# A change to a kernel

A Trainium2 kernel in raw Bass. Each change is traced through the code before it is run; then its result is given, and at the end why.

## The inputs

From the reference program:

~~~python
D_MODEL = 1024
BATCH = 1
SEQ = 512
DEPTH = 1
CHUNK = 64
GMLP_BLOCK = 128
GMLP_GROUPS = 8
GMLP_WIDTH = D_MODEL
GMLP_GROUP_WIDTH = GMLP_WIDTH // GMLP_GROUPS
HEAD_DIM = 64
N_HEADS = D_MODEL // HEAD_DIM
N_KV_HEADS = 4
WINDOW = 128
WINDOW_CHUNKS = WINDOW // CHUNK
ATTN_WIDTH = N_HEADS * HEAD_DIM
KV_WIDTH = N_KV_HEADS * HEAD_DIM
IN_SPLITS = (GMLP_WIDTH, GMLP_WIDTH, ATTN_WIDTH, KV_WIDTH, KV_WIDTH, D_MODEL, D_MODEL)
IN_WIDTH = sum(IN_SPLITS)
N_GROUPS = 4
EXPERTS_PER_GROUP = 8
N_EXPERTS = N_GROUPS * EXPERTS_PER_GROUP
TOP_K = 2
D_EXPERT = D_MODEL // 2
EPS = 1e-6
NEG_INF = -1e30
kernel_name = "hybrid_gmlp_swa_hmoe_block"
_drawn_inputs = setup_inputs
def setup_inputs(seed: int = 0) -> dict:
    key = jax.random.key(seed)
    ks = jax.random.split(key, 24)
    f32 = jnp.float32
    L = DEPTH
    def nrm(k, shape, scale):
        return jax.random.normal(k, shape, f32) * scale
    return {
        "x": nrm(ks[0], (BATCH, SEQ, D_MODEL), 1.0),
        "norm_mix_g": 1.0 + nrm(ks[1], (L, D_MODEL), 0.02),
        "w_in": nrm(ks[2], (L, D_MODEL, IN_WIDTH), D_MODEL ** -0.5),
        "gate_bias": nrm(ks[3], (L, 2 * D_MODEL), 0.1),
        "gmlp_ln_g": 1.0 + nrm(ks[4], (L, GMLP_WIDTH), 0.02),
        "gmlp_ln_b": nrm(ks[5], (L, GMLP_WIDTH), 0.02),
        "gmlp_w_s": nrm(ks[6], (L, GMLP_GROUPS, GMLP_BLOCK, GMLP_BLOCK), 0.5 * GMLP_BLOCK ** -0.5),
        "gmlp_b_s": 1.0 + nrm(ks[7], (L, GMLP_GROUPS, GMLP_BLOCK), 0.1),
        "attn_sinks": nrm(ks[8], (L, N_HEADS), 0.5),
        "w_branch_a": nrm(ks[9], (L, GMLP_WIDTH, D_MODEL), GMLP_WIDTH ** -0.5),
        "w_branch_b": nrm(ks[10], (L, ATTN_WIDTH, D_MODEL), ATTN_WIDTH ** -0.5),
        "w_out": nrm(ks[11], (L, D_MODEL, D_MODEL), D_MODEL ** -0.5),
        "norm_ffn_g": 1.0 + nrm(ks[12], (L, D_MODEL), 0.02),
        "w_router_group": nrm(ks[13], (L, D_MODEL, N_GROUPS), D_MODEL ** -0.5),
        "b_router_group": nrm(ks[14], (L, N_GROUPS), 0.01),
        "w_router_expert": nrm(ks[15], (L, D_MODEL, N_EXPERTS), D_MODEL ** -0.5),
        "b_router_expert": nrm(ks[16], (L, N_EXPERTS), 0.01),
        "w_gate": nrm(ks[17], (L, N_EXPERTS, D_MODEL, D_EXPERT), D_MODEL ** -0.5),
        "w_up": nrm(ks[18], (L, N_EXPERTS, D_MODEL, D_EXPERT), D_MODEL ** -0.5),
        "w_down": nrm(ks[19], (L, N_EXPERTS, D_EXPERT, D_MODEL), D_EXPERT ** -0.5),
        "norm_final_g": 1.0 + nrm(ks[20], (D_MODEL,), 0.02),
    }
def setup_inputs(seed=0):
    import zlib
    import numpy as np
    out = dict(_drawn_inputs(seed))
    spreads = {}
    factors = {'gmlp_ln_g': 3.913,
     'gmlp_ln_b': 4.912,
     'attn_sinks': 3.509,
     'b_router_group': 4.166,
     'b_router_expert': 3.314,
     'norm_final_g': 2.95}
    for name, (base, spread) in spreads.items():
        noise = np.random.default_rng([zlib.crc32(name.encode()), seed]).standard_normal(out[name].shape)
        drawn = base * np.exp(spread * noise) if base else spread * noise
        out[name] = __import__('jax').numpy.asarray(drawn.astype(out[name].dtype))
    for name, factor in factors.items():
        out[name] = (out[name] * factor).astype(out[name].dtype)
    return out
~~~

## The kernel

This version passes the check below. Parts that the changes do not touch are left out, as marked.

~~~python
from collections import namedtuple
from contextlib import ExitStack
import numpy as np
import concourse.bass as bass
from concourse import mybir
F32 = mybir.dt.float32
F32R = mybir.dt.float32r
BF16 = mybir.dt.bfloat16
F16 = mybir.dt.float16
I32 = mybir.dt.int32
ALU = mybir.AluOpType
ACT = mybir.ActivationFunctionType
AX = mybir.AxisListType
P = 128
# ... lines 15 to 19 left out
def build_block(nc, x, norm_mix_g, w_in, gate_bias, gmlp_ln_g, gmlp_ln_b, gmlp_w_s, gmlp_b_s,
                attn_sinks, w_branch_a, w_branch_b, w_out, norm_ffn_g, w_router_group,
                b_router_group, w_router_expert, b_router_expert, w_gate, w_up, w_down,
                norm_final_g, out):
    _, SEQ, D = x.shape
# ... lines 25 to 31 left out
    REP = H // KVH
# ... lines 33 to 36 left out
    DE = w_gate.shape[3]
    FT = DE // P
# ... lines 39 to 54 left out
    LAST = ITERS - 1
# ... lines 56 to 63 left out
    assert GROUPS == KT == 8 and TT == 4 and KVH == 4 and REP == 4 and HD == ROWS == 64 and FT == 4
    base = -(-nc.sbuf_base // 64) * 64
    def at(name, shape, dt, kb):
        return nc.alloc_sbuf_tensor_at(name, shape, dt, offset=base + int(kb * KB))
# ... lines 68 to 101 left out
    ident = at("ident", [P, P], F32, 218)
    small = at("small", [P, 220], F32, 218.5)
    R = [at(f"R{u}", [P, 8 * DE], F32, kb) for u, kb in enumerate((0, 32, 48, 64, 16, 80, 144, 160))]
# ... lines 105 to 110 left out
    first_down = [at(f"first_down{half}", [P, 4 * DE], F32, kb) for half, kb in enumerate((24, 136))]
# ... lines 112 to 119 left out
    packT = at("packT", [P, 2, KT, P], F32, 128)
    rows = at("rows", [P, KT * P], F32, 132)
    y_hi = at("y_hi", [P, D], F32R, 136)
    y_lo = at("y_lo", [P, D], F32R, 140)
    h_tok = at("h_tok", [P, TT, D], F32, 176)
    ffn_g = at("ffn_g", [P, D], F32, 192)
    w_router = at("w_router", [P, KT, NR], F32, 196)
    squares = at("squares", [P, 512], F32, 216)
    logits = at("logits", [P, TT, NR], F32, 198)
    b_router = at("b_router", [P, NR], F32, 198.5625)
    onehot = at("onehot", [P, TT, 2 * P], F32R, 192)
    onehotT = [at(f"onehotT{b}", [P, SEQ], F32R, kb) for b, kb in enumerate((196, 206))]
    silu_g = at("silu_g", [P, DE], F32, 200)
    actT = at("actT", [P, FT, P], F32, 200)
    act_rows = at("act_rows", [P, FT, P], F32, 202)
    sort_cmp = at("sort_cmp", [P, SORTED, SORTED], BF16, 194)
    order_cmp = at("order_cmp", [1, SORTED, SORTED], BF16, 194)
    weight_b = at("weight_b", [P, 2 * P], F32, 205)
    row_iota = at("row_iota", [P, 2 * P], F32, 213)
    weight_a = at("weight_a", [P, TT, 2 * P], F32, 214)
    final_g = at("final_g", [P, D], F32, 208)
    result = at("result", [P, TT, D], F32, 32)
    square_of = at("square_of", [P, 8, 512], F32, 0)
    taken = [0]
    def col(n):
        taken[0] += n
        assert taken[0] <= 220
        return small[:, taken[0] - n:taken[0]]
# ... lines 148 to 150 left out
    neg_max, sink_e, denom = ([col(REP) for _ in range(2)] for _ in range(3))
# ... lines 152 to 154 left out
    row_weight = [col(1) for _ in range(2)]
# ... lines 156 to 193 left out
    with ctx:
# ... lines 195 to 197 left out
        bank = low_banks + [by_side[:, side, :] for side in range(2)] + high_banks
        def sem(name):
            return ctx.enter_context(nc.semaphore(name))
        WIDE, TALL = 4, 8
# ... lines 202 to 284 left out
        Line = namedtuple("Line", "row_step onehot_ready pack_done pack_a pack_b gate_done up_done silu_ready rows_ready "
                          "rows_turned actT_ready y_left down_done y_hi_ready y_lo_ready weights_turned "
                          "row_weight_ready onehotT_ready spread_done h_added")
        main = Line(*(sem(name) for name in Line._fields))
# ... lines 289 to 300 left out
        gate_half_done, up_half_done, down_half_done = (sem(f"{name}_half_done") for name in ("gate", "up", "down"))
# ... lines 302 to 310 left out
            elif c < WO:
                if (c - GA) % 2 == 0:
                    eng.wait_ge(act_tile_done, 28 + (c - GA) + 2)
                else:
                    eng.wait_ge(dve_tile_done, (c - GA) + 1)
            elif c % 2 == 0:
                eng.wait_ge(half_used, 3 + (c - WO) // 2)
            else:
                eng.wait_ge(dve_tile_done, 16 + 4 * ((c - WO) // 2 + 1))
        PACK_BANKS = (2, 3, 7, 4)
        def packs_done(line, g):
# ... lines 322 to 327 stand in the diff
        def experts_of(i):
            return 4 if i in QUAD_ROUNDS else 2
        steps = [(i, m, a) for i in range(ITERS) for m in range(3) for a in range(experts_of(i) // 2)]
        step_at = {key: k for k, key in enumerate(steps)}
        STEPS_DONE = len(steps)
        LAST_STEPS = (STEPS_DONE - 2, STEPS_DONE - 1)
        FINAL_TOKENS = ((0, 1), (1, 2), (2, 4))
        LAST_PARTS = ((0, 2, 0, 2), (2, 4, 0, 1), (2, 3, 1, 2), (3, 4, 1, 2))
        assert STEPS_DONE % 4 == 0
# ... lines 337 to 343 stand in the diff
        def home(k, s):
            if (k, s) in ((NINTH_FROM, 1), (NINTH_TO, 0)):
                return ninth
            if NINTH_FROM < k < NINTH_TO:
                return R[(2 * k + s - 1) % 8]
            return R[0] if k == NINTH_FROM else R[1] if k == NINTH_TO else R[2 * slot_of(k) + s]
# ... lines 350 to 356 stand in the diff
                         (home(k, 0), home(k, 1))) for k in ks]
        def over_slot(j, q, m):
            slot = (3 * q + m) % 4
            return [Slot(over_slot_loaded[slot], 32 * (3 * j + (3 * q + m) // 4 + 1), (R[2 * slot], R[2 * slot + 1]))]
        STEPS = 2 * CHUNKS
        def step_of(n):
            return n // CHUNKS, n % CHUNKS
        block = ctx.enter_context(nc.Block())
        @block.sync
        def _(sp):
            def load_unit(c):
# ... lines 368 to 374 left out
            def load_part(k, s, w, e, c0, c1):
                part = slice(c0 * DE, c1 * DE)
                sp.dma_start(home(k, s)[:, part].rearrange("p (a n) -> p a n", a=1),
                             w[0, bass.ds(e, 1), :, :].rearrange("a (p c) n -> p a (c n)", p=P)[:, :, part]
                             ).then_inc(LOADED[k], 16)
            def load_step(slot, w, e0, e1, loaded=slot_loaded):
                for s, e in enumerate((e0, e1)):
# ... lines 382 to 413 left out
            sp.dma_start(hn_rows[0:1, :].rearrange("o (a n) -> (o a) n", n=HD), ident[HD:HD + D // HD, 0:HD]).then_inc(hn_stored, 16)
            wait_unit_used(sp, WO - 2)
            sp.dma_start(first_gate[:, :], flat(w_gate, 0)[:, 0:4 * DE]).then_inc(slot_loaded[0], 16)
            sp.dma_start(first_down[0][:, :], flat(w_down, 0)[:, 0:4 * DE]).then_inc(slot_loaded[2], 16)
            sp.dma_start(R[0][:, :], flat(w_up, 2)).then_inc(up_ahead, 16)
# ... lines 419 to 421 left out
            load_step(1, w_up, 0, 1)
            load_unit(UNITS - 1)
            sp.dma_start(R[1][:, 0:6 * DE], flat(w_gate, 1)[:, 0:6 * DE]).then_inc(slot_loaded[0], 16)
            sp.dma_start(gate_rest[:, :], flat(w_gate, 1)[:, 6 * DE:8 * DE]).then_inc(slot_loaded[0], 16)
# ... lines 426 to 428 left out
            sp.dma_start(R[7][:, 0:4 * DE], flat(w_gate, 3)[:, 0:4 * DE]).then_inc(slot_loaded[3], 16)
            sp.dma_start(ninth[:, 0:4 * DE], flat(w_up, 3)[:, 0:4 * DE]).then_inc(up_ahead, 16)
            sp.wait_ge(dve_tile_done, 24)
            sp.dma_start(R[7][:, 4 * DE:8 * DE], flat(w_gate, 3)[:, 4 * DE:8 * DE]).then_inc(slot_loaded[3], 16)
            sp.dma_start(ninth[:, 4 * DE:8 * DE], flat(w_up, 3)[:, 4 * DE:8 * DE]).then_inc(up_ahead, 16)
# ... lines 434 to 437 left out
            sp.dma_start(gate_tail[:, :], flat(w_gate, 0)[:, 6 * DE:8 * DE]).then_inc(slot_loaded[0], 16)
            sp.wait_ge(logits_done, TT)
            sp.dma_start(gate_sixth[:, :], flat(w_gate, 0)[:, 5 * DE:6 * DE]).then_inc(slot_loaded[0], 16)
            sp.dma_start(R[6][:, :], flat(w_gate, 2)).then_inc(slot_loaded[3], 16)
            sp.wait_ge(masks_ready, 1)
            sp.dma_start(gate_fifth[:, :], flat(w_gate, 0)[:, 4 * DE:5 * DE]).then_inc(slot_loaded[0], 16)
            sp.dma_start(first_down[1][:, :], flat(w_down, 0)[:, 4 * DE:8 * DE]).then_inc(spare_loaded, 16)
            def load_overflow():
                sp.wait_ge(routed, 1)
                n_over = sp.value_load(ov_count[0:1, 0:1], min_val=0, max_val=OV_TILES)
                with sp.If(n_over > 0):
                    with sp.Fori(0, OV_PAIRS // 4) as j:
                        for q in range(4):
# ... lines 451 to 454 left out
                            for m, w in enumerate((w_gate, w_up, w_down)):
                                load_step((3 * q + m) % 4, w, e0, e1, over_slot_loaded)
                    sp.wait_ge(over_pair_free, OV_PAIRS + 1)
            DONE = (main.gate_done, main.up_done, main.down_done)
            def ordered_expert(n):
                return sp.value_load(order[0:1, n:n + 1], min_val=0, max_val=NE - 1)
            def load_behind_gate(part, c0, c1):
                sp.wait_ge(gate_half_done, part + 1)
                load_part(5, 0, w_down, 2, c0, c1)
            load_behind_gate(0, *GATE_PARTS[0])
            sp.wait_ge(ordered, 1)
            quad = {1: ordered_expert(1)}
            load_part(6, 1, w_gate, quad[1], 0, 2)
            load_behind_gate(1, *GATE_PARTS[1])
            load_part(6, 1, w_gate, quad[1], 2, 4)
            load_behind_gate(2, *GATE_PARTS[2])
            quad[0] = ordered_expert(0)
            for n, (c0, c1) in enumerate(UP_PARTS):
                if c1 < KT:
                    sp.wait_ge(up_half_done, n + 1)
                else:
                    sp.wait_ge(main.up_done, 1)
# ... lines 477 to 490 stand in the diff
            sp.wait_ge(up_half_done, len(UP_PARTS) + 1)
            load_part(8, 1, w_up, quad[1], 0, 4)
            load_part(9, 0, w_up, quad[2], 0, 4)
# ... lines 494 to 506 stand in the diff
            sp.wait_ge(main.gate_done, 3)
            load_part(10, 1, w_down, quad[1], 4, 8)
            load_part(11, 0, w_down, quad[2], 4, 8)
            load_part(11, 1, w_down, quad[3], 4, 8)
            for i in range(OVER_AT, ITERS):
                n_e, r = experts_of(i), sum(experts_of(j) for j in range(FIXED // 2, i))
                if i == OVER_AT:
                    load_overflow()
                chosen = [ordered_expert(r + s) for s in range(n_e)]
                for m, w in enumerate((w_gate, w_up, w_down)):
                    for a in range(n_e // 2):
                        k = step_at[i, m, a]
                        i4, m4, _ = steps[k - 4]
# ... lines 520 to 525 left out
                        for part, (c0, c1, n0, n1) in enumerate(LAST_PARTS):
                            for s in range(4):
                                sp.dma_start(home(LAST_STEPS[s // 2], s % 2)[:, :]
                                             .rearrange("p (a c n) -> p a c n", a=1, c=FT)[:, :, c0:c1, n0 * 512:n1 * 512],
                                             w_down[0, bass.ds(chosen[s], 1), :, :]
                                             .rearrange("a (p c) n -> p a c n", p=P)[:, :, c0:c1, n0 * 512:n1 * 512]
# ... lines 532 to 538 left out
        def _(pool):
            pool.memset(ident[:, :], 0.0).then_inc(ident_made, 1)
            pool.wait_ge(ident_made, 1)
            pool.affine_select(out=ident[:, :], in_=ident[:, :], compare_op=ALU.not_equal, fill=1.0, base=0,
# ... lines 543 to 588 left out
        def _(pe):
            def idle_products(n):
                for _ in range(n):
                    pe.matmul(bank[3][:, 0:P], ident[:, :], ident[:, :], start=True, stop=True)
            def turn_x(pair):
                for t in (2 * pair, 2 * pair + 1):
                    pe.wait_ge(x_normed, t + 1)
                    for k in range(WIDE):
                        at_col = k // 2 * 2 * P + t % 2 * P
                        mm = pe.transpose(bank[4 + 2 * pair + k % 2][:, at_col:at_col + P], xn_tok[:, t, k * P:(k + 1) * P], ident[:, :])
# ... lines 599 to 605 left out
            pe.transpose(bank[0][:, 0:5 * KT], vec_rows[:, :], ident[0:5 * KT, 0:5 * KT]).then_inc(vecs_psum, 1)
# ... lines 607 to 612 left out
            def wide_unit(c, kh, xT_hi, xT_lo, done, before_last=None):
# ... lines 614 to 616 left out
                for t in range(TT):
# ... lines 618 to 623 left out
                    for k in range(WIDE):
# ... lines 625 to 633 left out
                        first, last = (kh == 0 and k == 0), (kh == 1 and k == WIDE - 1)
                        pe.matmul(dst, xT_hi[:, kk, ts], w_h[:, k, :], start=first, stop=False)
                        pe.matmul(dst, xT_hi[:, kk, ts], w_l[:, k, :], start=False, stop=False)
                        mm = pe.matmul(dst, xT_lo[:, kk, ts], w_h[:, k, :], start=False, stop=last)
# ... lines 638 to 641 left out
            def first_unit():
# ... lines 643 to 645 left out
                def turn_upper(k):
                    for t in range(TT):
                        mm = pe.transpose(bank[4 + k][:, t * P:(t + 1) * P], xn_tok[:, t, (WIDE + k) * P:(WIDE + k + 1) * P],
                                          ident[:, :])
# ... lines 650 to 685 left out
            def attention_slot(s):
# ... lines 687 to 714 left out
                if 2 <= s < STEPS + 2:
                    _, n = step_of(s - 2)
# ... lines 717 to 720 left out
                    for r in range(REP):
                        mm = pe.transpose(bank[5 + s % 2][0:P if n else HD, r * P:(r + 1) * P], probs[s % 2][:, r, keys], ident[:, :])
                    mm.then_inc(turned, 1)
            for c in range(ZV, Q):
# ... lines 725 to 728 left out
                if c == 1:
                    pe.wait_ge(consts_loaded, 16 * 6)
                    for g in range(GROUPS):
                        mm = pe.transpose(bank[6 + g // 4][:, (g % 4) * P:(g % 4 + 1) * P], ws_nat[:, g, :], ident[:, :])
# ... lines 733 to 736 left out
            for c in range(ZU, GA):
                for m in range(2):
                    g = 2 * (c - ZU) + m
                    act_tile(c, m, 20 + g)
                    if g == 0:
                        pe.wait_ge(wsT_ready, 1)
                        pe.wait_ge(act_tile_read, 20)
                        for j in range(2):
                            for t in range(TT):
                                mm = pe.transpose(bank[6 + j][:, t * P:(t + 1) * P], vaT[:, j, t * P:(t + 1) * P], ident[:, :])
                        mm.then_inc(va_psum, 1)
                        for j in range(2):
                            for t in range(TT - 1):
                                mm = pe.transpose(bank[4 + j][:, t * P:(t + 1) * P],
                                                  vaT[:, j, t * P + HD:(t + 1) * P + HD], ident[:, :])
# ... lines 752 to 782 left out
            def turn_h(t):
# ... lines 784 to 787 left out
                for c in range(KT):
                    mm = pe.transpose(bank[4 + 2 * (t % 2) + c // 4][:, (c % 4) * P:(c % 4 + 1) * P],
                                      h_tok[:, t, c * P:(c + 1) * P], ident[:, :])
# ... lines 791 to 813 left out
            def keep_warm(n):
                for _ in range(n):
                    pe.matmul(bank[4][:, :], ident[:, :], h_tok[:, 0, 0:512], start=True, stop=True)
# ... lines 817 to 837 left out
            def turn_fetched(r, n, b):
                pe.wait_ge(rows_landed, 16 * r)
                for c in range(4 * n, 4 * n + 4):
                    mm = pe.transpose(bank[b][:, c % 4 * P:(c % 4 + 1) * P], rows[:, c * P:(c + 1) * P], ident[:, :])
# ... lines 842 to 849 left out
            def gather_rows(line, g):
                pe.wait_ge(line.onehot_ready, g)
                for c in range(KT):
                    for t in range(TT):
                        for part in (hn_hi, hn_lo):
                            mm = pe.matmul(bank[PACK_BANKS[c // 2]][:, (c % 2) * 2 * P:(c % 2 + 1) * 2 * P],
                                           part[:, t, c, :], onehot[:, t, :],
                                           start=(t == 0 and part is hn_hi), stop=(t == TT - 1 and part is hn_lo))
                    if c % 2 == 1:
                        mm.then_inc(line.pack_done, 1)
            def gather_half(n):
                for part in (hn_hi, hn_lo):
                    for t in range(TT):
                        mm = pe.matmul(bank[2 + n][:, :], onehot[:, t, P:2 * P],
                                       part[:, t, 4 * n:4 * n + 4, :].rearrange("p c q -> p (c q)"),
                                       start=(part is hn_hi and t == 0), stop=(part is hn_lo and t == TT - 1))
                mm.then_inc(main.pack_done, 1)
            def turn_gathered(n):
                pe.wait_ge((rows_left, rows_right)[n], 1)
                for c in range(4 * n, 4 * n + 4):
                    mm = pe.transpose(bank[2 + n][:, c % 4 * P:(c % 4 + 1) * P], rows[:, c * P:(c + 1) * P], ident[:, :])
                mm.then_inc((left_turned, right_turned)[n], 1)
            def project(line, slots, side, dst, done, packed=None, half_done=None, part_of=None, gathered=None, halves=(4,)):
# ... lines 873 to 876 left out
                for c in range(KT):
                    if gathered is not None and c % 4 == 0:
                        pe.wait_ge(line.pack_b if c else line.pack_a, gathered)
                    if packed is not None and c % 2 == 0:
# ... lines 881 to 885 left out
                    if half_done is not None and c + 1 in halves:
                        mm.then_inc(half_done, 1)
                mm.then_inc(done, 1)
            def first_gate_part(s, c):
                if s == 0:
                    tile, c0 = (first_gate, 0) if c < 4 else (gate_fifth, 4) if c == 4 else (gate_sixth, 5) if c == 5 else (gate_tail, 6)
                else:
                    tile, c0 = (R[1], 0) if c < 6 else (gate_rest, 6)
                return tile[:, (c - c0) * DE:(c - c0 + 1) * DE]
            def turn_weights(line, odd):
                for t in range(TT):
# ... lines 897 to 908 stand in the diff
                w = P // n_e
                dones = line.y_left, line.down_done
                if half_done is not None:
                    if i == 0:
                        pe.wait_ge(spare_loaded, 16)
# ... lines 914 to 919 stand in the diff
                                if i == s == 0:
                                    w_s = first_down[c // 2][:, c % 2 * D:(c % 2 + 1) * D]
                                mm = pe.matmul(bank[5 + n][s * w:(s + 1) * w, :], actT[:, c, s * w:(s + 1) * w],
                                               w_s[:, n * 512:(n + 1) * 512],
# ... lines 924 to 930 stand in the diff
                    if added is not None:
                        pe.wait_ge(line.h_added, added + n)
                    for c in range(FT):
                        for s in range(n_e):
                            mm = pe.matmul(bank[5 + n][s * w:(s + 1) * w, :], actT[:, c, s * w:(s + 1) * w],
                                           slots[s // 2].tiles[s % 2][:, c * D + n * 512:c * D + (n + 1) * 512],
                                           start=(c == 0), stop=(c == FT - 1))
                    mm.then_inc(done, 1)
            def project_last_down(slots, part):
                pe.wait_ge(last_loaded[part], 64)
                w = P // 4
                c0, c1, n0, n1 = LAST_PARTS[part]
                for c in range(c0, c1):
                    for n, done in ((0, main.y_left), (1, main.down_done))[n0:n1]:
                        for s in range(4):
                            mm = pe.matmul(bank[5 + n][s * w:(s + 1) * w, :], actT[:, c, s * w:(s + 1) * w],
                                           slots[s // 2].tiles[s % 2][:, c * D + n * 512:c * D + (n + 1) * 512],
                                           start=(c == 0), stop=(c == FT - 1))
                        if c == FT - 1:
# ... lines 950 to 961 left out
            def start_final(j):
                n, t, b = FINAL[j]
                pe.matmul(bank[b][:, :], ident[:, :], h_tok[:, t, n * 512:(n + 1) * 512], start=True, stop=False)
# ... lines 965 to 976 left out
            def fill(n, b=3):
                pe.matmul(bank[b][:, 0:n], ident[:, :], h_tok[:, 0, 0:n], start=True, stop=True)
            for _ in range(3):
                fill(256, 4)
            pe.wait_ge(hn_ready, TT)
            gather_first(0)
            number_rows(1, 1)
            gather_first(1)
            def run_round(i):
                odd = i % 2
                side = odd if i > 2 else 0
                if i >= 2 and i != OVER_AT:
# ... lines 989 to 995 stand in the diff
                    turn_weights(main, odd)
                if i == 1:
                    number_rows(2, 2)
                project(main, slots_of(i, 1), side, bank[1], main.up_done, half_done=up_half_done if i < 2 else None,
                        halves=[c1 for _, c1 in UP_PARTS[:-1]] if i == 0 else (2, 4))
                if i == 0:
                    pe.wait_ge(first_weights, 1)
                    turn_weights(main, odd)
                if i == 1:
                    pe.wait_ge(row_token_ready, 2)
# ... lines 1006 to 1016 stand in the diff
                    pe.wait_ge(main.onehotT_ready, i + 1)
                    spread(main, i - 1, 1, 1 - odd)
                if i == 0:
                    pe.wait_ge(ranks_read, 1)
                project_down(main, slots_of(i, 2), i, 8 * (i - 1) + 3 if i else None, None if i > 1 else down_half_done)
                if i == 1:
                    pe.wait_ge(main.h_added, 8 * i)
                    for n in range(2):
                        turn_fetched(2, n, 2 + n)
                if i == 2:
                    pe.wait_ge(main.h_added, 8 * i)
# ... lines 1028 to 1036 left out
            def finish():
                last, odd = LAST, LAST % 2
                pe.wait_ge(main.h_added, 8 * (last - 1))
                project(main, slots_of(last, 0), odd, bank[0], main.gate_done, packed=None if odd else last + 1)
                turn_weights(main, odd)
                for k in range(KT):
                    mm = pe.matmul(bank[1 if k < 4 else 4][:, (k % 4) * P:(k % 4 + 1) * P],
                                   final_gT[:, k:k + 1].to_broadcast([P, P]), ident[:, :], start=True, stop=True)
                mm.then_inc(final_g_psum, 1)
                spread(main, last - 1, 0, 1 - odd)
                pe.wait_ge(final_g_ready, 2)
                pe.wait_ge(main.silu_ready, last + 1)
                pe.wait_ge(main.onehotT_ready, last + 1)
                spread(main, last - 1, 1, 1 - odd)
                pe.wait_ge(main.h_added, 8 * last)
                for j in (0, 1, 2, 4):
                    start_final(j)
# ... lines 1054 to 1060 stand in the diff
                start_final(5)
                project_last_down(slots_of(last, 2), 1)
                project_last_down(slots_of(last, 2), 2)
                pe.wait_ge(main.y_hi_ready, 2 * last + 1)
                for j in range(4):
                    high_final(j)
                pe.wait_ge(main.y_lo_ready, 2 * last + 1)
                low_final(0)
                low_final(1)
                project_last_down(slots_of(last, 2), 3)
                low_final(2)
                low_final(3)
                start_split(6)
                pe.wait_ge(main.y_hi_ready, 2 * last + 2)
                for j in range(4, 7):
                    high_final(j)
                pe.wait_ge(main.y_lo_ready, 2 * last + 2)
# ... lines 1078 to 1082 left out
            def run_overflow():
                pe.wait_ge(main.h_added, 8 * OVER_AT)
                with pe.Fori(0, OV_PAIRS // 4) as j:
                    for q in range(4):
# ... lines 1087 to 1092 left out
                        turn_rows(over, o)
# ... lines 1094 to 1118 left out
        def _(act):
# ... lines 1120 to 1125 left out
            def split_hi(c):
# ... lines 1127 to 1129 left out
                act.activation(whi[c % 2][:, :], raw[c % 2][:, :], ACT.Copy).then_inc(hi_split, 1)
# ... lines 1131 to 1138 left out
            def attention_slot(s):
                if 2 <= s < STEPS + 2:
                    _, n = step_of(s - 2)
# ... lines 1142 to 1145 left out
                    act.activation(probsT[s % 2][keys, :, :], bank[5 + s % 2][keys, :].rearrange("k (r q) -> k r q", r=REP),
                                   ACT.Copy).then_inc(probsT_ready, 1)
                if s < STEPS:
                    _, n = step_of(s)
# ... lines 1150 to 1164 left out
            def first_high(k):
                cols = slice(k * 512, (k + 1) * 512)
                act.wait_ge(first_loaded[k], 16)
                act.activation(whi[0][:, cols], raw[0][:, cols], ACT.Copy).then_inc(first_hi if k < WIDE - 1 else hi_split, 1)
            def high_x(pair, k):
# ... lines 1170 to 1172 left out
                act.activation(xnT_hi[:, k, pair * 2 * P:(pair + 1) * 2 * P],
                               bank[4 + 2 * pair + k % 2][:, k // 2 * 2 * P:(k // 2 + 1) * 2 * P], ACT.Copy,
# ... lines 1175 to 1191 left out
            for k in range(WIDE, KT):
                act.wait_ge(xnT_psum, k - 1)
                act.activation(xnT_hi[:, k, :], bank[k][:, :], ACT.Copy, scale=mix_g[:, k:k + 1]).then_inc(xhi_ready, 1)
# ... lines 1195 to 1202 left out
            for c in range(Q, ZU):
                start_unit(c)
                for m in range(2):
# ... lines 1206 to 1209 left out
                    if 8 <= j < 10:
                        act.activation(kT[:, j - 8, :], bank[j % 2][:, :], ACT.Copy).then_inc(act_tile_read, 1)
                    else:
                        dst = qT[:, j, :] if j < 8 else vaT[:, j - 10, :]
                        act.activation(dst, bank[j % 2][:, :], ACT.Copy).then_inc(act_tile_read, 1)
# ... lines 1215 to 1248 left out
            def copy_hgT(t, half):
                act.wait_ge(hgT_psum, t + 1)
                act.activation(hgT[t // 2][:, 4 * half:4 * half + 4, (t % 2) * P:(t % 2 + 1) * P],
                               bank[4 + 2 * (t % 2) + half][:, :].rearrange("p (c q) -> p c q", c=4),
                               ACT.Copy).then_inc(hgT_c if half else hgT_a, 1)
# ... lines 1254 to 1257 left out
            def scale_h(t):
                act.wait_ge(rstd_ready, t // 2 + 1)
                act.wait_ge(hg_ready, TT + t + 1)
                act.activation(hn[:, t, :, :], hg[:, t, :, :], ACT.Copy, scale=rstd[:, t:t + 1]).then_inc(hn_ready, 1)
            def high_h(t):
                act.activation(hn_hi[:, t, :, :], hn[:, t, :, :], ACT.Copy).then_inc(hn_hi_ready, 1)
# ... lines 1264 to 1278 left out
            def copy_pack(line, g):
                for c in (0, 4):
                    act.wait_ge(line.pack_done, packs_done(line, g) + c // 2 + 1)
                    act.activation(packT[:, :, c:c + 2, :].rearrange("p o c q -> p c o q"),
                                   bank[PACK_BANKS[c // 2]][:, :].rearrange("p (c o q) -> p c o q", c=2, o=2),
                                   ACT.Copy).then_inc(line.pack_a, 1)
            def copy_rows(n):
                act.wait_ge(main.pack_done, n + 1)
                act.activation(rows[:, n * 512:(n + 1) * 512], bank[2 + n][:, :], ACT.Copy).then_inc((rows_left, rows_right)[n], 1)
            def copy_turned(r, n, b):
                act.wait_ge((left_turned, right_turned)[n], r + 1)
                if 0 < r < 3:
                    act.wait_ge(main.up_done, r)
                act.activation(packT[:, r // 3, 4 * n:4 * n + 4, :], bank[b][:, :].rearrange("p (c q) -> p c q", c=4),
                               ACT.Copy).then_inc((main.pack_a, main.pack_b)[n], 1)
            def silu_rows(line, i):
                act.wait_ge(line.gate_done, i + 1)
                act.activation(silu_g[:, :], bank[0][:, :], ACT.Silu).then_inc(line.silu_ready, 1)
            def expert_pair(line, i, odd):
# ... lines 1298 to 1304 stand in the diff
                act.wait_ge((line.y_left, line.down_done)[n], i + 1)
                act.activation(y_hi[:, n * 512:(n + 1) * 512], bank[5 + n][:, :], ACT.Copy,
                               scale=row_weight[odd]).then_inc(line.y_hi_ready, 1)
            def turn_and_scale(line, i, odd):
                copy_actT(line, i)
                scale_rows(line, i, odd)
            def scale_rows(line, i, odd):
                act.wait_ge(line.row_weight_ready, i + 1)
                for n in range(2):
                    high_y(line, i, odd, n)
            copy_turned(0, 0, 2)
            for i in range(LAST):
                if i == OVER_AT:
                    n_over = act.value_load(ov_count[0:1, 0:1], min_val=0, max_val=OV_TILES)
                    with act.If(n_over > 0):
                        with act.Fori(0, OV_PAIRS // 2) as g:
                            copy_pack(over, g)
                            for odd in range(2):
                                expert_pair(over, 2 * g + odd, odd)
                        copy_pack(over, OV_PAIRS // 2)
                if i > 2:
                    expert_pair(main, i, i % 2)
                    if i % 2:
                        copy_pack(main, i // 2 + 1)
# ... lines 1329 to 1340 stand in the diff
                    high_h(2)
                    high_h(3)
                scale_rows(main, i, i % 2)
                if i == 2:
                    for n in range(2):
                        copy_rows(n)
                    for n in range(2):
                        copy_turned(3, n, 2 + n)
            act.wait_ge(main.gate_done, LAST + 1)
            act.activation(silu_g[:, :], bank[0][:, :], ACT.Silu).then_inc(main.silu_ready, 1)
            act.wait_ge(final_g_psum, 1)
            for n in range(2):
                act.activation(final_g[:, n * 512:(n + 1) * 512], bank[1 + 3 * n][:, :], ACT.Copy).then_inc(final_g_ready, 1)
            act.activation(x_root[:, 0:1], eps_col, ACT.Sqrt)
            act.wait_ge(main.h_added, 8 * LAST)
            act.activation(ident_r[:, :], ident[:, :], ACT.Copy)
            for j in range(2):
                act.activation(h_high[:, j, :], h_tok[:, 2 + j, 512:1024], ACT.Copy).then_inc(hn_hi_ready, 1)
            copy_actT(main, LAST)
# ... lines 1360 to 1370 left out
            def scale_y(j):
                n, t, b = FINAL[j]
                half = result[:, t, n * 512:(n + 1) * 512]
                act.activation(half, half, ACT.Copy, scale=rstd[:, t:t + 1]).then_inc(result_high, 1)
# ... lines 1375 to 1393 left out
        def _(dve):
# ... lines 1395 to 1399 left out
            def inverse_root(y, value, biased=False):
# ... lines 1401 to 1403 left out
                for _ in range(3):
# ... lines 1405 to 1416 left out
            def make_alibi():
# ... lines 1418 to 1422 left out
                for h in range(H):
                    pair, side, rr = h // (2 * REP), h // REP % 2, h % 2
                    half = slice(h % REP // 2 * HD, (h % REP // 2 + 1) * HD)
                    last = dve.tensor_scalar(alibi[half, pair * REP + 2 * side + rr, :], dist[half, :], -slopes[h], None, ALU.mult)
                last.then_inc(alibi_ready, 1)
                then(dve.tensor_scalar(gate_b, gate_b, 0.5, None, ALU.mult))
            def layernorm_stats():
                dve.wait_ge(consts_loaded, 16 * 6)
                for t in range(TT):
                    dve.wait_ge(act_tile_read, 4 + t + 1)
                    for n in range(2):
                        last = dve.bn_stats(ln_stats[:, t * 12 + n * 6:t * 12 + (n + 1) * 6],
                                            v_tok[:, t, n * 512:(n + 1) * 512])
                    then(last)
# ... lines 1437 to 1444 left out
            def attention_slot(s):
                if 1 <= s < STEPS + 1:
                    _, n = step_of(s - 1)
# ... lines 1448 to 1525 left out
            for c in range(ZV, Q):
# ... lines 1527 to 1530 left out
                if c == 1:
                    dve.wait_ge(wsT_psum, 1)
                    for g4 in range(2):
                        last = dve.tensor_copy(wsT[:, 4 * g4:4 * g4 + 4, :],
                                               bank[6 + g4][:, :].rearrange("p (g i) -> p g i", g=4))
                    then(last)
# ... lines 1537 to 1543 left out
            for c in range(ZU, GA):
                for m in range(2):
# ... lines 1546 to 1548 left out
                    if g == 0:
                        dve.wait_ge(va_psum, 1)
                        for j in range(2):
                            last = dve.tensor_copy(va_even[:, :, j * P:(j + 1) * P],
                                                   bank[6 + j][:, :].rearrange("p (t c) -> p t c", t=TT))
                        last.then_inc(va_ready, 1)
                        dve.wait_ge(va_psum, 2)
                        for j in range(2):
                            last = dve.tensor_copy(va_odd[:, :, j * P:(j + 1) * P],
                                                   bank[4 + j][:, 0:(TT - 1) * P].rearrange("p (t c) -> p t c", t=TT - 1))
                        last.then_inc(va_ready, 1)
# ... lines 1560 to 1666 left out
            gmax, _, p_group, v1, v2, gap = r4[:6]
# ... lines 1668 to 1703 left out
            def mask_rows(r, numbers):
                cols = slice(r % 2 * P, (r % 2 + 1) * P)
                for t in range(TT):
                    for k, row in enumerate((row_first, row_second)):
# ... lines 1708 to 1783 left out
            def final_rows():
# ... lines 1785 to 1808 left out
                src, dst, shift = scan_a, scan_b, 1
                while shift < NE:
                    dve.tensor_copy(dst[:, 0:shift], src[:, 0:shift])
                    then(dve.tensor_tensor(dst[:, shift:], src[:, shift:], src[:, 0:NE - shift], ALU.add))
                    src, dst, shift = dst, src, 2 * shift
                sums = src
                then(dve.tensor_tensor(delta[:, :], sums[:, :], tiles_ov[:, :], ALU.subtract))
                then(dve.tensor_scalar(delta[:, :], delta[:, :], float(ROWS), float(OV_ROW - 2 * P), ALU.mult, ALU.add))
                then(dve.tensor_tensor(delta[:, :], delta[:, :], base_row[:, :], ALU.subtract))
                then(dve.tensor_tensor(delta[:, :], delta[:, :], cap[:, :], ALU.subtract))
                then(dve.tensor_tensor(beyond[:, :, :], beyond[:, :, :], wide_e(delta), ALU.mult))
                then(dve.tensor_tensor(em[:, :, :], rank[:, :, :], wide_e(base_row), ALU.add))
                then(dve.tensor_tensor(em[:, :, :], em[:, :, :], beyond[:, :, :], ALU.add))
                pick_rows(em[:, :, :])
                mask_rows(2, row_short)
                then(dve.tensor_tensor(ov_cmp[:, :, :], sums[0:1, :].unsqueeze(1).to_broadcast([1, OV_TILES, NE]),
                                       ov_iota[:, 0:OV_TILES].unsqueeze(2).to_broadcast([1, OV_TILES, NE]), ALU.is_le))
                then(dve.tensor_reduce(ov_id[:, 0:OV_TILES], ov_cmp[:, :, :], AX.X, ALU.add))
                then(dve.tensor_scalar(ov_id[:, 0:OV_TILES], ov_id[:, 0:OV_TILES], float(NE - 1), None, ALU.min))
                then(dve.tensor_copy(ov_expert[:, :], ov_id[:, 0:OV_TILES]))
                dve.tensor_copy(ov_count[:, :], sums[0:1, NE - 1:NE]).then_inc(routed, 1)
            def row_weights(line, i, odd):
                dve.wait_ge(line.weights_turned, i + 1)
                dve.tensor_reduce(row_weight[odd], bank[7][:, :], AX.X, ALU.add).then_inc(line.row_weight_ready, 1)
                dve.tensor_scalar(onehotT[odd][:, :], bank[7][:, :], 0.0, None, ALU.is_gt).then_inc(line.onehotT_ready, 1)
# ... lines 1834 to 1842 stand in the diff
                    dve.wait_ge(line.y_hi_ready, 2 * i + n + 1)
                    dve.scalar_tensor_tensor(out=y_lo[:, n * 512:(n + 1) * 512], in0=bank[5 + n][:, :], scalar=row_weight[odd],
                                             in1=y_hi[:, n * 512:(n + 1) * 512].bitcast(F32), op0=ALU.mult,
                                             op1=ALU.subtract).then_inc(line.y_lo_ready, 1)
            def add_rows(line, i):
                for n in range(2):
                    for t in range(TT):
                        dve.wait_ge(line.spread_done, 8 * i + TT * n + t + 1)
                        part = h_tok[:, t, n * 512:(n + 1) * 512]
                        dve.tensor_tensor(part, bank[spread_banks(line, i)[n][t]][:, :], part, ALU.add).then_inc(line.h_added, 1)
            def copy_right(r, b):
# ... lines 1854 to 1964 left out
_INS = ["x", "norm_mix_g", "w_in", "gate_bias", "gmlp_ln_g", "gmlp_ln_b", "gmlp_w_s", "gmlp_b_s",
        "attn_sinks", "w_branch_a", "w_branch_b", "w_out", "norm_ffn_g", "w_router_group",
        "b_router_group", "w_router_expert", "b_router_expert", "w_gate", "w_up", "w_down",
# ... lines 1968 to 1982 left out
~~~

## The check

Each version is built for the chip and then run in the instruction-level simulator with its race detector on. The run must end, and the outputs must be finite and agree with the reference within bounds. A version can fail by a data race, a semaphore race, a deadlock, NaN or inf, wrong values, a read of memory that it has not written, or a refusal by the build. The simulator fills memory that was never written with NaN and refuses most reads of bytes that still belong to an earlier tile.

## Change 1, to the kernel above

~~~diff
--- before.py
+++ after.py
@@ -322,6 +322,8 @@
             return 4 * g - 6 if line is main else 4 * g
         SPREAD_BANKS = ((2, 3, 5, 6), (7, 0, 1, 2))
         GATE_FIRST = ((0, 2, 3, 5), (6, 7, 1, 2))
+        def acted(line, i):
+            return i + 2 if line is main else i + 1
         def spread_banks(line, i):
             return GATE_FIRST if line is main and i == OVER_AT - 1 else SPREAD_BANKS
         FINAL = ((0, 0, 2), (0, 1, 3), (0, 2, 0), (0, 3, 1), (1, 0, 7), (1, 1, 4), (1, 2, 5), (1, 3, 6))
@@ -337,7 +339,7 @@
         NINTH_FROM, NINTH_TO = 4, 9
         FIRST_LOADED = (96, 32, 32, 48)
         GATE_PARTS = ((0, 2), (2, 4), (4, 6))
-        UP_PARTS = ((0, 2), (2, 4), (4, 8))
+        UP_PARTS = ((0, 2), (2, 4), (4, 6), (6, 8))
         Slot = namedtuple("Slot", "loaded count tiles")
         def slot_of(k):
             return k if k < NINTH_FROM else (k - 1) % 4
@@ -350,7 +352,7 @@
         LOADED = {k: slot_loaded[k] for k in range(4)}
         LOADED |= {4: up_ahead, 5: down_ahead, 6: slot_loaded[0], 7: slot_loaded[2], 8: slot_loaded[3], 9: up_ahead}
         LOADED |= {k: slot_loaded[slot_of(k)] for k in range(10, STEPS_DONE)}
-        COUNT = dict(enumerate(FIRST_LOADED)) | {4: 48, 5: 16 * (1 + len(GATE_PARTS) + len(UP_PARTS)), 6: 16 * (len(UP_PARTS) + 3), 7: 64, 8: 64, 9: 64, 10: 64, 11: 64}
+        COUNT = dict(enumerate(FIRST_LOADED)) | {4: 48, 5: 16 * (1 + len(GATE_PARTS) + len(UP_PARTS)), 6: 16 * (len(UP_PARTS) + 4), 7: 96, 8: 80, 9: 64, 10: 64, 11: 64}
         def slots_of(i, m):
             ks = [step_at[i, m, a] for a in range(experts_of(i) // 2)]
             return [Slot(LOADED[k], sum(COUNT.get(q, 32) for q in range(k + 1) if LOADED[q] is LOADED[k]),
@@ -477,14 +479,16 @@
                 load_part(5, 1, w_down, 3, c0, c1)
                 load_part(6, 0, w_gate, quad[0], c0, c1)
             quad |= {n: ordered_expert(n) for n in (2, 3)}
-            sp.wait_ge(down_half_done, 1)
-            load_part(6, 1, w_gate, quad[1], 4, 8)
-            load_part(7, 0, w_gate, quad[2], 0, 4)
+            for c in range(2):
+                sp.wait_ge(down_half_done, c + 1)
+                load_part(6, 1, w_gate, quad[1], 4 + 2 * c, 6 + 2 * c)
+                load_part(7, 0, w_gate, quad[2], 2 * c, 2 * c + 2)
             sp.wait_ge(main.down_done, 1)
             load_part(7, 0, w_gate, quad[2], 4, 8)
-            sp.wait_ge(gate_half_done, len(GATE_PARTS) + 1)
-            load_part(7, 1, w_gate, quad[3], 0, 4)
-            load_part(8, 0, w_up, quad[0], 0, 4)
+            for n in range(2):
+                sp.wait_ge(gate_half_done, len(GATE_PARTS) + n + 1)
+                load_part(7, 1, w_gate, quad[3], 2 * n, 2 * n + 2)
+                load_part(8, 0, w_up, quad[0], 2 * n, 2 * n + 2)
             sp.wait_ge(main.gate_done, 2)
             load_part(7, 1, w_gate, quad[3], 4, 8)
             load_part(8, 0, w_up, quad[0], 4, 8)
@@ -494,13 +498,13 @@
             sp.wait_ge(main.up_done, 2)
             load_part(8, 1, w_up, quad[1], 4, 8)
             load_part(9, 0, w_up, quad[2], 4, 8)
-            sp.wait_ge(down_half_done, 2)
+            sp.wait_ge(down_half_done, 3)
             load_part(9, 1, w_up, quad[3], 0, 4)
             sp.wait_ge(main.down_done, 2)
             load_part(9, 1, w_up, quad[3], 4, 8)
             load_part(10, 0, w_down, quad[0], 0, 4)
             load_part(10, 0, w_down, quad[0], 4, 8)
-            sp.wait_ge(gate_half_done, len(GATE_PARTS) + 2)
+            sp.wait_ge(gate_half_done, len(GATE_PARTS) + 3)
             load_part(10, 1, w_down, quad[1], 0, 4)
             load_part(11, 0, w_down, quad[2], 0, 4)
             load_part(11, 1, w_down, quad[3], 0, 4)
@@ -897,12 +901,18 @@
                     mm = pe.transpose(bank[7][:, t * P:(t + 1) * P], weight_a[:, t, odd * P:(odd + 1) * P], ident[:, :])
                 mm.then_inc(line.weights_turned, 1)
             def turn_rows(line, i):
-                pe.wait_ge(line.rows_ready, i + 1)
+                pe.wait_ge(line.rows_ready, acted(line, i))
                 for c in range(FT):
                     mm = pe.transpose(bank[4][:, c * P:(c + 1) * P], act_rows[:, c, :], ident[:, :])
                 mm.then_inc(line.rows_turned, 1)
+            def turn_first_rows():
+                for h in range(2):
+                    pe.wait_ge(main.rows_ready, h + 1)
+                    for c in range(2 * h, 2 * h + 2):
+                        mm = pe.transpose(bank[4 - 4 * h][:, c * P:(c + 1) * P], act_rows[:, c, :], ident[:, :])
+                    mm.then_inc(main.rows_turned, 1)
             def project_down(line, slots, i, added, half_done=None):
-                pe.wait_ge(line.actT_ready, i + 1)
+                pe.wait_ge(line.actT_ready, 1 if half_done is not None and i == 0 else acted(line, i))
                 for slot in slots:
                     pe.wait_ge(slot.loaded, slot.count)
                 n_e = 2 * len(slots)
@@ -914,6 +924,8 @@
                     else:
                         pe.wait_ge(line.h_added, added + 1)
                     for c in range(FT):
+                        if i == 0 and c == FT // 2:
+                            pe.wait_ge(main.actT_ready, 2)
                         for n in range(2):
                             for s in range(n_e):
                                 w_s = slots[s // 2].tiles[s % 2][:, c * D:(c + 1) * D]
@@ -924,7 +936,7 @@
                                                start=(c == 0), stop=(c == FT - 1))
                             if c == FT - 1:
                                 mm.then_inc(dones[n], 1)
-                        if c == FT // 2 - 1:
+                        if c == FT // 2 - 1 or i == c == 0:
                             mm.then_inc(half_done, 1)
                     return
                 for n, done in enumerate(dones):
@@ -989,7 +1001,7 @@
                     pe.wait_ge(main.h_added, 8 * (i - 1))
                 project(main, slots_of(i, 0), side, bank[0], main.gate_done, packed=None if odd or i < 4 else i + 1,
                         half_done=gate_half_done if i < 3 else None, part_of=None if i else first_gate_part,
-                        gathered=i + 1 if i < 4 else None, halves=[c1 for _, c1 in GATE_PARTS] if i == 0 else (4,))
+                        gathered=i + 1 if i < 4 else None, halves=[c1 for _, c1 in GATE_PARTS] if i == 0 else (2, 4) if i == 1 else (4,))
                 if i == OVER_AT:
                     pe.wait_ge(main.h_added, 8 * i)
                 if i:
@@ -1006,11 +1018,13 @@
                 if i not in (0, OVER_AT):
                     spread(main, i - 1, 0, 1 - odd)
                 elif i == 0:
+                    turn_first_rows()
                     for n in range(2):
                         turn_fetched(1, n, 2 + n)
                 else:
                     fill(512)
-                turn_rows(main, i)
+                if i:
+                    turn_rows(main, i)
                 if i == OVER_AT:
                     fill(256)
                 if i not in (0, OVER_AT):
@@ -1054,7 +1068,7 @@
                 project(main, slots_of(last, 1), odd, bank[1], main.up_done)
                 turn_rows(main, last)
                 start_final(3)
-                pe.wait_ge(main.actT_ready, last + 1)
+                pe.wait_ge(main.actT_ready, acted(main, last))
                 project_last_down(slots_of(last, 2), 0)
                 fill(512, 4)
                 fill(512, 4)
@@ -1298,7 +1312,7 @@
                 silu_rows(line, i)
                 turn_and_scale(line, i, odd)
             def copy_actT(line, i):
-                act.wait_ge(line.rows_turned, i + 1)
+                act.wait_ge(line.rows_turned, acted(line, i))
                 act.activation(actT[:, :, :], bank[4][:, :].rearrange("p (c q) -> p c q", c=FT),
                                ACT.Copy).then_inc(line.actT_ready, 1)
             def high_y(line, i, odd, n):
@@ -1329,12 +1343,17 @@
                     continue
                 silu_rows(main, i)
                 if i == 0:
+                    for h in range(2):
+                        act.wait_ge(main.rows_turned, h + 1)
+                        act.activation(actT[:, 2 * h:2 * h + 2, :], bank[4 - 4 * h][:, 2 * h * P:(2 * h + 2) * P]
+                                       .rearrange("p (c q) -> p c q", c=2), ACT.Copy).then_inc(main.actT_ready, 1)
                     copy_turned(1, 0, 2)
                 if i == 2:
                     act.wait_ge(main.up_done, 3)
                     high_h(0)
                     high_h(1)
-                copy_actT(main, i)
+                if i:
+                    copy_actT(main, i)
                 if i == 1:
                     copy_turned(2, 0, 2)
                 if i == 2:
@@ -1834,9 +1853,12 @@
             def act_on_rows(line, i):
                 dve.wait_ge(line.silu_ready, i + 1)
                 dve.wait_ge(line.up_done, i + 1)
-                dve.tensor_tensor(act_rows[:, :, :].rearrange("q c p -> q p c"),
-                                  silu_g[:, :].rearrange("q (p c) -> q p c", c=FT),
-                                  bank[1][:, :].rearrange("q (p c) -> q p c", c=FT), ALU.mult).then_inc(line.rows_ready, 1)
+                step = FT // 2 if line is main and i == 0 else FT
+                for c in range(0, FT, step):
+                    dve.tensor_tensor(act_rows[:, c:c + step, :].rearrange("q c p -> q p c"),
+                                      silu_g[:, :].rearrange("q (p c) -> q p c", c=FT)[:, :, c:c + step],
+                                      bank[1][:, :].rearrange("q (p c) -> q p c", c=FT)[:, :, c:c + step],
+                                      ALU.mult).then_inc(line.rows_ready, 1)
             def low_y(line, i, odd, halves=(0, 1)):
                 dve.wait_ge(line.row_weight_ready, i + 1)
                 for n in halves:
~~~

### Trace

1. Hunks in order.
 - `acted(line, i)`: new helper, `i + 2` for main, `i + 1` otherwise.
 - `UP_PARTS`: three parts become four; this moves `up_half_done`, `down_ahead` and `slot_loaded[0]`.
 - `COUNT`: entries 6, 7 and 8 change.
 - SP loads: the pieces into R[4], R[5], R[6] and R[7] are split, and the `down_half_done` and `gate_half_done` targets are renumbered.
 - `turn_rows` waits on `acted`. `turn_first_rows` is new, with banks 4 and 0, `rows_ready` and `rows_turned`.
 - `project_down`: waits `actT_ready` 1, then 2 at c = 2, in round 0; one more `down_half_done` increment at c = 0.
 - `run_round`: gate halves (2, 4) in round 1; the first turn is moved before `turn_fetched`.
 - `finish` and `copy_actT` use `acted`.
 - ACT round 0 copies actT in two halves, from bank 4 and bank 0.
 - DVE `act_on_rows` splits its multiply in two for main round 0, over act_rows, silu_g and bank 1.

2. `up_half_done`. Round 0 uses `[c1 for _, c1 in UP_PARTS[:-1]]` = [2, 4, 6], 3 increments; round 1 uses (2, 4), total 5. SP waits 1, 2, 3, then `main.up_done` 1 for the part ending at KT = 8, then `len(UP_PARTS) + 1` = 5, which is round 1 after c = 3. The following loads write columns 0 to 4. It agrees.

3. `gate_half_done`. Round 0 gives 3, round 1 now gives 2 (total 5), round 2 gives 1 (total 6). SP waits 3+0+1 = 4, 3+1+1 = 5, and later 3+3 = 6. At 4, round 1's c = 0 and 1 are done, and columns 0 to 2 of home(7,1) = R[(14+1-1)%8] = R[6] and home(8,0) = R[15%8] = R[7] are overwritten. Those are home(3,0) and home(3,1), the gate weights of round 1. The pieces match.

4. `down_half_done`. Round 0: `c == FT // 2 - 1 or i == c == 0` gives increments at c = 0 and c = 1; round 1 gives one at c = 1, total 3. SP waits 1, 2, then 3. Does writing columns 4 to 6 of home(6,1) after count 1 hurt anything? home(6,1) = R[12%8] = R[4], at 16 KB; columns 4*DE onward start at 24 KB, where `first_down[0]` stands. Columns 4 to 6 are 24 to 28 KB, which is `first_down[0][:, 0:D]`, read only at c = 0. The second pass writes 28 to 32 KB, read at c = 1. home(7,0) = R[13%8] = R[5], the down weights of expert 1; c reads columns 2c to 2c+2 in units of DE, the same pieces. The Trainium skill's TensorE page says matmuls complete in program order, so the increment on the last matmul of each c covers its predecessors.

5. Load counts. k = 6: four pieces of (6,0) and pieces 0-2, 2-4, 4-6, 6-8 of (6,1), 16*(4+4), as written. k = 7: (7,0) has 2+1 and (7,1) has 2+1, six loads, 96. k = 8: (8,0) has 3 and (8,1) has 2, five loads, 80. k = 5: 16*(1+3+4) grows by one with `UP_PARTS`, matching the extra `load_part(5, 1, ...)`. All agree.

6. Row semaphores. DVE: round 0 increments `rows_ready` twice, each later main round once, so after round i the total is i+2. PE in `turn_rows(main, 1)` waits 3; `rows_turned` totals 2 after round 0 and 3 after round 1; `copy_actT(main, 1)` waits 3; `project_down` for i = 1 waits 3. The last round waits LAST+2 in `turn_rows`, in `copy_actT` and before `project_last_down`. The over line keeps i+1, with full-width steps. No cycle appears in round 0: DVE needs silu and up; PE needs `rows_ready` 1 then 2; ACT needs `rows_turned` 1 then 2; then `project_down` proceeds.

7. PSUM in the new turn. h = 0 writes bank 4 columns 0 to 255; h = 1 writes bank 0 columns 256 to 511. Was bank 0 finished with? It held the gate result, read by ACT's Silu before `silu_ready` 1; DVE waits for that before `rows_ready`, and PE waits for `rows_ready`. ACT reads bank 4 while PE may write bank 0, so the two do not meet. Round 1's gate writes bank 0 only after `project_down` of round 0 waited `actT_ready` 2, which covers ACT's read of bank 0. Closed.

8. SBUF operands of the split multiply. Is everything that DVE reads for its second half still intact when ACT writes the first half of actT? The allocations are `silu_g = at("silu_g", [P, DE], F32, 200)` and `actT = at("actT", [P, FT, P], F32, 200)`. Both are 512 fp32 values, 2048 bytes, at the same 200 KB: the same bytes.
 - DVE's first op (c = 0) reads `silu_g` viewed `(p c) -> q p c` at c = 0, 1: flat columns 0, 1, 4, 5, ..., 508, 509.
 - DVE's second op (c = 2) reads flat columns 2, 3, 6, 7, ..., 510, 511.
 - ACT with h = 0 writes `actT[:, 0:2, :]`, flat columns 0 to 255. These contain 2, 3, 6, 7, ..., 254, 255, which the second op reads.

9. What orders ACT's first write after DVE's second op? ACT waits `rows_turned >= h + 1` = 1. That increment comes from the h = 0 transposes, whose only new wait is `main.rows_ready` 1, satisfied by DVE's first op alone. DVE's second op raises `rows_ready` to 2, but PE asks for 2 only in h = 1, after the increment of `rows_turned` to 1. ACT's earlier waits in this path, `gate_done` and the rest of `silu_rows`, precede the DVE work. So no chain runs from the second op's read to ACT's first write.

10. Could the old form have had the same hole? There, one DVE op read the whole of silu_g, incremented `rows_ready` once, and ACT wrote actT after `rows_turned` from transposes behind it, so every read of silu_g was ordered first. The split removed that for half the reads. The Trainium skill's overview page describes engines as independent processors joined only by semaphores. DVE being in order does not hold ACT back. Two transposes and an ACT start may well overlap the 256-element second multiply.

11. Other sharing: act_rows sits at 202 to 204 KB, separate from actT. The second DVE op writes rows c = 2, 3 of act_rows while PE reads rows 0, 1: disjoint. ACT's h = 1 write waits `rows_turned` 2, which is behind `rows_ready` 2, so it is ordered after both DVE reads. Only the h = 0 write is exposed.

12. Weighing. Counts, load pieces and banks hold. The aliasing of silu_g and actT leaves DVE's second read and ACT's first write of columns 0 to 255 unordered in round 0. This is present in the dependency structure on every schedule; wrong values would be a possible consequence only when ACT really gets ahead. The race detector is expected to report it first, as a data race in SBUF between VectorE and ScalarE.

Verdict before the run: it fails with a data race (chance of passing: 4 in 100).

### Result

The version failed with a data race.

~~~text
RaceCondition: Single-core race (core 0)
WRITE(actT_130) without proper synchronization with prior op READ(silu_g_129) which is DVE instruction #484, but this WRITE is only synchronized with DVE instructions through #483.
Prior Instruction I-8953 : DVE TensorTensor out=[dt.float32@act_rows_131_set+256:[[512, 128], [1, 128], [128, 2]]] in=[dt.float32@silu_g_129_set+2:[[512, 128], [4, 128], [1, 2]], dt.float32@bank1_set+2:[[512, 128], [4, 128], [1, 2]]] op=AluOpType.mult  update:S[rows_ready]++1
Current Instruction I-7715 : ACT Activation wait:S[rows_turned]>=1 out=[dt.float32@actT_130_set:[[512, 128], [1, 256]]] in=[dt.float32@by_side_set+512:[[1024, 128], [1, 256]], 0, 1, 0] func=ActivationFunctionType.Copy  update:S[actT_ready]++1
~~~

## Trying a fix

Steps 8 and 9 found it: I-8953, DVE #484, reads `silu_g` from +2 while I-7715, waiting only `rows_turned` >= 1, writes `actT` columns 0 to 255, synchronized through #483. ACT must wait for `rows_ready` 2 before that write; PE's early first turn stays.

~~~diff
--- before.py
+++ after.py
@@ -1344,4 +1344,5 @@
                 silu_rows(main, i)
                 if i == 0:
+                    act.wait_ge(main.rows_ready, 2)
                     for h in range(2):
                         act.wait_ge(main.rows_turned, h + 1)
~~~

The second multiply raises `rows_ready` to 2 on completion, so both ACT copies now follow every read of `silu_g`. The wait closes no cycle: DVE needs only `silu_ready` 1 and `up_done` 1 for it. The third increment needs `silu_ready` 2, which ACT gives after this wait, so the target is safe. No byte or count moves. The remaining risk is a second fault behind this one, such as an unprinted wait on a renumbered semaphore. Chance of passing: 88 in 100.

The patched version passed the check.

The run confirms that the message's pair is ordered and that no second fault stood behind it in the simulator; the patched version was not run on a chip. The patch cures the fault. It gives up the overlap of ACT's first copy with the second multiply, but keeps PE's early first turn and the halved copies. Another place to mend is the placement of `actT` or `silu_g` at 200: separate bytes for the first half would keep that overlap. Whether such bytes are free at that time rests partly on allocations in left-out lines.

## Why change 1 failed

A write must be ordered after every earlier read of its bytes, and a wait covers only what precedes the increments that it counts. The rule rests on the overview page of the Trainium skill, which says that engines synchronize only through semaphores and calls unsynchronized concurrent access a real hazard. Before the change one multiply read all of `silu_g` before its single increment, and `copy_actT` waited behind it. On a chip, ACT could overwrite unread silu values, giving wrong results.

The trace in hindsight. The forecast was right, and by the real cause. Steps 8 and 9 decided it, and both hold. Recounted: `up_half_done` 5, `gate_half_done` 6, `down_half_done` 3, and loads of 128, 96 and 80 for k = 6, 7 and 8 all hold. The semaphore and load counts in steps 2 to 6 are carried unchanged into the patched version, which passed; that supports them. Step 10's claim that the overlap may well happen is a timing estimate that no run shows.

To carry over. When one producing instruction is split so that a consumer can start earlier, check what the later piece still reads against what the early consumer's chain writes, and what the later piece still writes against what that chain reads or writes, by allocated address rather than by name.
